# A change to a kernel

A Trainium2 kernel in Tile for eight cores. Each change is traced through the code before it is run; then its result is given, and at the end why.

## The inputs

From the reference program:

~~~python
D_MODEL = 1024
BATCH = 1
SEQ = 1024
DEPTH = 1
D_ATTN = D_MODEL // 2
HEAD_DIM_A = 64
N_HEADS_A = D_ATTN // HEAD_DIM_A
DILATED_BRANCHES = ((128, 1), (512, 4), (2048, 16))
BAND_BLOCK = 128
D_MLSTM = D_MODEL // 2
N_HEADS_M = 4
HEAD_DIM_M = D_MLSTM // N_HEADS_M
CONV_WIDTH = 4
MLSTM_CHUNK = 128
D_MIX = D_ATTN + D_MLSTM
PROJ_WIDTHS = (D_ATTN, D_ATTN, D_ATTN, D_MLSTM, D_MLSTM, D_MLSTM, N_HEADS_M, N_HEADS_M)
N_EXPERTS = 32
TOP_K = 4
D_EXPERT = D_MODEL
SWIGLU_LIMIT = 7.0
SWIGLU_ALPHA = 1.702
MOE_BLOCK = 128
DEEPNORM_ALPHA = (2 * DEPTH) ** 0.25
DEEPNORM_BETA = (8 * DEPTH) ** -0.25
LN_EPS = 1e-5
RMS_EPS = 1e-6
kernel_name = "hymba_dilated_mlstm_moe_deepnorm"
~~~

The reference program's inputs, by name, type and shape, before any split over the cores:

~~~text
x: bfloat16 [1, 1024, 1024]
w_in: bfloat16 [1, 1024, 3080]
conv_w: bfloat16 [1, 4, 512]
conv_b: bfloat16 [1, 512]
w_mq: bfloat16 [1, 4, 128, 128]
w_mk: bfloat16 [1, 4, 128, 128]
b_igate: bfloat16 [1, 4]
b_fgate: bfloat16 [1, 4]
mnorm_g: bfloat16 [1, 512]
w_out: bfloat16 [1, 1024, 1024]
ln1_g: bfloat16 [1, 1024]
ln1_b: bfloat16 [1, 1024]
w_router: bfloat16 [1, 1024, 32]
b_router: bfloat16 [1, 32]
w_gate: bfloat16 [1, 32, 1024, 1024]
b_gate: bfloat16 [1, 32, 1024]
w_up: bfloat16 [1, 32, 1024, 1024]
b_up: bfloat16 [1, 32, 1024]
w_down: bfloat16 [1, 32, 1024, 1024]
b_down: bfloat16 [1, 32, 1024]
ln2_g: bfloat16 [1, 1024]
ln2_b: bfloat16 [1, 1024]
~~~

## The kernel

This version passes the check below. Parts that the changes do not touch are left out, as marked.

~~~python
import numpy as np
import concourse.bass as bass
from concourse import mybir
from concourse.replica_groups import PhysicalAddress, get_dma_mask_from_physical, logical_to_physical_core_id
BF = mybir.dt.bfloat16
F32 = mybir.dt.float32
U32 = mybir.dt.uint32
I32 = mybir.dt.int32
CAP = 256
SYNC = mybir.DependencyInfo(mybir.DependencyClass.Sync, mybir.DependencyReason.SCHED_ONLY)
ALU = mybir.AluOpType
ACT = mybir.ActivationFunctionType
# ... lines 13 to 37 left out
def _consts():
# ... lines 39 to 54 left out
    perm2 = [(f == 4 * (p % 32) + r) for r in range(4)]
    perm3 = [(f == 8 * (p % 16) + b) for b in range(8)]
    own2 = (np.arange(4)[None, :] == p // 32)
    own3 = (np.arange(8)[None, :] == p // 16)
# ... lines 59 to 67 left out
def kernel(tc, ins, outs):
# ... lines 69 to 78 left out
    pid = nc.partition_id()
    hd = pid // 2
# ... lines 81 to 83 left out
    with tc.sbuf_pool(name="wpool", bufs=4) as wpool, tc.sbuf_pool(name="keep", bufs=1) as keep, tc.sbuf_pool(name="b16", bufs=2) as b16p:
        psc = tc.psum_pool(name="ps", bufs=6)
        psp = psc.__enter__()
        poc = tc.psum_pool(name="po", bufs=2)
        pop = poc.__enter__()
        def ps(dt=F32, shape=None):
            return psp.tile(shape or [128, 512], dt, name="ps", tag="ps")
# ... lines 91 to 94 left out
        idb = idt[:]
# ... lines 96 to 105 left out
        own2 = cb[:, 1568:1572]
        own3 = cb[:, 1572:1580]
        perm2 = cb[:, 1580:2092].rearrange("p (r f) -> p r f", r=4)
        perm3 = cb[:, 2092:3116].rearrange("p (r f) -> p r f", r=8)
        idf = cf[:, 0:128]
        tri_f = cf[:, 128:256]
        ones_f = cf[:, 256:384]
# ... lines 113 to 121 left out
        brt = keep.tile([128, 32], BF, name="brt")
        cols = keep.tile([128, 128], F32, name="cols")
# ... lines 124 to 131 left out
        mx_ = mix.__enter__()
        b2c = tc.sbuf_pool(name="b2", bufs=16)
        b2p = b2c.__enter__()
        f4c = tc.sbuf_pool(name="f4", bufs=2)
        f4p = f4c.__enter__()
        ptp = tc.sbuf_pool(name="ptp", bufs=3)
        ptpool = ptp.__enter__()
        s2c = tc.sbuf_pool(name="s2", bufs=4)
        s2p = s2c.__enter__()
        def b2t(shape, name):
            return b2p.tile(shape, BF, name=name, tag="b2")
# ... lines 143 to 145 left out
        zt = b2t([128, 1024], "zt")
        nc.vector.memset(zt[:], 0.0)
        spin = ps()
        def keep_busy(n, src):
            for i in range(n):
                nc.tensor.matmul(spin[:], src[:, 0:128], src[:, 0:512], start=True, stop=True, skip_group_check=True)
# ... lines 152 to 156 left out
        xT = b16p.tile([128, 8, 1024], BF, name="xT", tag="b16")
        ws = mx_.tile([128, 8, 392], BF, name="ws")
        def wcol(c0, n, o):
            src = w_in[0, :, bass.ds(c0, n)].rearrange("(k p) c -> p k c", p=128)
            nc.sync.dma_start(out=ws[:, :, o:o + n], in_=src, allow_slow_non_contiguous=True)
# ... lines 162 to 165 left out
        wcol(pid * 64, 64, 0)
        wcol(pid * 64 + 512, 64, 64)
        for t in range(4, 8):
            xload(t)
        wcol(hd * 128 + 1536, 128, 256)
        nc.sync.dma_start(out=ws[:, :, 384:392], in_=w_in[0, :, 3072:3080].rearrange("(k p) c -> p k c", p=128), allow_slow_non_contiguous=True)
        for o, nm, k in ((0, "b_gate", 32), (32, "b_up", 32), (64, "b_down", 32), (96, "mnorm_g", 4), (100, "ln1_g", 8), (108, "ln1_b", 8),
                         (116, "conv_w", 4), (120, "conv_b", 1)):
            src = ins[nm][0]
            if len(src.shape) == 2:
                src = src.rearrange("a b -> (a b)")
            nc.scalar.dma_start(out=rows[o:o + k, :], in_=src.rearrange("(k p) -> k p", p=128))
        big = mx_.tile([128, 2], BF, name="big")
        nc.scalar.dma_start(out=big[:, 0:1], in_=ins["b_igate"][0].partition_broadcast(128), allow_slow_non_contiguous=True)
        nc.scalar.dma_start(out=big[:, 1:2], in_=ins["b_fgate"][0].partition_broadcast(128), allow_slow_non_contiguous=True)
        nc.sync.dma_start(out=cb[:, 0:NM], in_=cbf_d[:, 0:NM])
        nc.sync.dma_start(out=cf[:], in_=cf_d[:, :])
        wcol(pid * 64 + 1024, 64, 128)
        wcol(pid * 64 + 2048, 64, 192)
# ... lines 185 to 190 left out
        wr = mx_.tile([128, 8, 32], BF, name="wr")
        nc.sync.dma_start(out=wr[:], in_=ins["w_router"][0].rearrange("(k p) c -> p k c", p=128))
        nc.sync.dma_start(out=brt[:], in_=ins["b_router"][0].partition_broadcast(128))
        nc.sync.dma_start(out=xo[:], in_=x[0, bass.ds(pid * 128, 128), :])
        def xpose(t):
            p = ps(BF, [128, 8, 128])
            for d in range(8):
                nc.tensor.transpose(p[:, d, :], xs[:, t, 128 * d:128 * d + 128], idb)
            (nc.vector.tensor_copy if t % 2 else nc.scalar.copy)(xT[:, :, 128 * t:128 * t + 128], p[:])
        def proj(o, n, h):
            p = ps()
            for d in range(8):
                nc.tensor.matmul(p[0:n, :], ws[:, d, o:o + n], xT[:, d, 512 * h:512 * h + 512], start=d == 0, stop=d == 7)
            return p
        xm = b2t([128, 1028], "xm")
# ... lines 206 to 210 left out
        pcol = ps(BF, [128, 128])
        nc.tensor.transpose(pcol[:], rows[:], idb)
        nc.vector.tensor_copy(cols[:], pcol[:])
        bge = cols[:, 0:32].rearrange("p (e k) -> p e k", e=4)
        bue = cols[:, 32:64].rearrange("p (e k) -> p e k", e=4)
        bde = cols[:, 64:96].rearrange("p (e k) -> p e k", e=4)
        g1c = cols[:, 100:108]
        b1c = cols[:, 108:116]
        qT = b2t([65, 1024], "qT")
        kT = b2t([65, 1024], "kT")
        nc.gpsimd.memset(kT[64:65, :], -1.0)
        nc.gpsimd.memset(qT[64:65, :], 0.0)
        def qkproj(h):
            p = proj(0, 128, h)
            nc.scalar.copy(qT[0:64, 512 * h:512 * h + 512], p[0:64, :])
            nc.vector.tensor_copy(kT[0:64, 512 * h:512 * h + 512], p[64:128, :])
        mxs = mx_.tile([128, 24], BF, name="mxs")
        def s4(tl, r, b0, n):
            return tl[:, bass.ds(r + 512 * b0, n, step=4)]
        def s8(tl, b):
            return tl[:, bass.ds(b, 128, step=8)]
        def score(o, q, k, mask, first):
            nc.tensor.matmul(o, idb, mask, start=first, stop=False, skip_group_check=True)
            nc.tensor.matmul(o, q, k, start=False, stop=True, skip_group_check=True)
        def p1_local(g):
            p = ps(F32, [128, 2, 256])
            for i in range(2):
                b = 2 * g + i
                qb = qT[:, 128 * b:128 * b + 128]
                if b == 0:
                    score(p[:, i, 128:256], qb, kT[:, 0:128], m_cur, True)
                else:
                    score(p[:, i, :], qb, kT[:, 128 * b - 128:128 * b + 128], m_prev_cur, i == 0)
            if g == 0:
                nc.vector.reduce_max(mxs[:, 0:1], p[:, 0, 128:256], axis=AX.X)
                nc.vector.reduce_max(mxs[:, 1:2], p[:, 1, :], axis=AX.X)
            else:
                nc.vector.reduce_max(mxs[:, 2 * g:2 * g + 2], p[:], axis=AX.X)
        def p1_four():
            p = ps(F32, [128, 4, 128])
            for r in range(4):
                score(p[:, r, :], s4(qT, r, 0, 128), s4(kT, r, 0, 128), m_cur, r == 0)
            nc.vector.reduce_max(mxs[:, 8:12], p[:], axis=AX.X)
        def p1_four2(g):
            p = ps(F32, [128, 2, 256])
            for i in range(2):
                r = 2 * g + i
                score(p[:, i, :], s4(qT, r, 1, 128), s4(kT, r, 0, 256), m_prev_cur, i == 0)
            nc.vector.reduce_max(mxs[:, 12 + 2 * g:14 + 2 * g], p[:], axis=AX.X)
        def p1_eight(g):
            p = ps(F32, [128, 4, 128])
            for i in range(4):
                b = 4 * g + i
                score(p[:, i, :], s8(qT, b), s8(kT, b), m_blk, i == 0)
            nc.vector.reduce_max(mxs[:, 16 + 4 * g:20 + 4 * g], p[:], axis=AX.X)
# ... lines 266 to 270 left out
        for w in range(4):
            nc.vector.tensor_scalar(dg[:, w, :], idb, cols[:, 116 + w:117 + w], None, ALU.mult)
        wo = b16p.tile([128, 8, 1024], BF, name="wo", tag="b16")
        nc.sync.dma_start(out=wo[0:64], in_=ins["w_out"][0, 0:512, :].rearrange("(s p) c -> p s c", p=64))
        nc.sync.dma_start(out=wo[64:128], in_=ins["w_out"][0, 512:1024, :].rearrange("(s p) c -> p s c", p=64))
        for tl, nm in ((g1, "ln1_g"), (b1, "ln1_b"), (g2, "ln2_g"), (b2, "ln2_b")):
            nc.sync.dma_start(out=tl[:], in_=ins[nm][0].partition_broadcast(128))
        wts = {}
        def load_w(i, pool, halves=(0, 1)):
            e, nm = i // 3, ("w_gate", "w_up", "w_down")[i % 3]
            if (e, nm) not in wts:
                wts[e, nm] = pool.tile([128, 8, 1024], BF, name="wt", tag="b16" if pool is b16p else "wt")
            return [nc.sync.dma_start(out=wts[e, nm][:, 4 * hf:4 * hf + 4, :],
                                      in_=ins[nm][0, e, 512 * hf:512 * hf + 512, :].rearrange("(k p) c -> p k c", p=128)) for hf in halves]
        for i in range(4):
# ... lines 286 to 321 stand in the diff
        xcT = b2t([128, 1024], "xcT")
        cneg = cols[:, 121:122]
        nc.vector.tensor_scalar(cneg, cols[:, 120:121], -1.0, None, ALU.mult)
        def conv(h):
            hs = slice(512 * h, 512 * h + 512)
            pc = ps()
            for w in range(4):
                nc.tensor.matmul(pc[:], dg[:, w, :], xm[:, 1 + w + 512 * h:1 + w + 512 * h + 512], start=w == 0, stop=w == 3)
            sg = s2p.tile([128, 512], F32, name="sg", tag="s2")
            nc.scalar.activation(sg[:], pc[:], ACT.Exp, scale=-1.0, bias=cneg)
            nc.scalar.activation(sg[:], sg[:], ACT.Ln, bias=1.0)
            nc.scalar.activation(sg[:], sg[:], ACT.Exp, scale=-1.0)
            nc.vector.scalar_tensor_tensor(xcT[:, hs], pc[:], cols[:, 120:121], sg[:], ALU.add, ALU.mult)
        vT = b2t([128, 1024], "vT")
        def vproj(h):
            p = proj(128, 128, h)
            nc.scalar.copy(vT[:, 512 * h:512 * h + 512], p[:])
        va = mx_.tile([128, 3, 8, 128], BF, name="va")
# ... lines 340 to 358 stand in the diff
        wcol_ = mx_.tile([128, 8], F32, name="wcol_")
# ... lines 360 to 372 stand in the diff
            nc.vector.tensor_tensor_scan(Bb[:, 4 * h:4 * h + 4, :].rearrange("p c t -> p (c t)"), pbb[:].rearrange("p c t -> p (c t)"),
# ... lines 374 to 384 stand in the diff
                    nc.vector.scalar_tensor_tensor(Xh[:, c, :], mTf, bj[:, 4 * h + c:4 * h + c + 1], Bb[:, 4 * h + c, :], ALU.add, ALU.subtract)
                c0 = 1 if h == 0 else 0
                nc.gpsimd.tensor_tensor(Rh[:, c0:4, :], Bend[:, 4 * h + c0 - 1:4 * h + 3].unsqueeze(2).to_broadcast([128, 4 - c0, 128]), Bb[:, 4 * h + c0:4 * h + 4, :], ALU.subtract)
                Xs.append(Xh)
# ... lines 389 to 421 stand in the diff
            (nc.scalar.copy if h else nc.vector.tensor_copy)(qT[64:65, 512 * h:512 * h + 512], p[0:1, :])
        po = [pop.tile([128, 512], F32, name=f"po{h}", tag="po") for h in range(2)]
        opened = [True, True]
        def pv(h, o, vt, pt):
            nc.tensor.matmul(o, vt, pt, start=opened[h], stop=False, skip_group_check=True)
            opened[h] = False
        units = []
        for b in range(8):
            n = 256 if b < 7 else 128
            units.append((kT[:, 128 * b:128 * b + 128], qT[:, 128 * b:128 * b + n], mT_cur_next[:, 0:n], va[:, 0, b, :],
                          [(128 * b + 128 * i, 1) for i in range(n // 128)], n))
        for b in range(8):
            units.append((s8(kT, b), s8(qT, b), mT_blk, va[:, 2, b, :], b, 128))
        for r in range(4):
            for b in range(2):
                n = 256 if b == 0 else 128
                units.append((s4(kT, r, b, 128), s4(qT, r, b, n), mT_cur_next[:, 0:n], va[:, 1, 2 * r + b, :],
                              [(r + 512 * (b + i), 4) for i in range(n // 128)], n))
        groups = []
        cur, tot = [], 0
        for u in units:
            if tot + u[5] > 512:
                groups.append((cur, tot))
                cur, tot = [], 0
# ... lines 446 to 457 stand in the diff
                        pv(h, po[h][:, bass.ds(outsl, 64, step=8)], vt, pt[:, off + 64 * h:off + 64 * h + 64])
                else:
                    for i, (s0, stp) in enumerate(outsl):
                        pv(s0 // 512, po[s0 // 512][:, bass.ds(s0 % 512, 128, step=stp)], vt, pt[:, off + 128 * i:off + 128 * i + 128])
        qm = b2t([128, 1024], "qm")
        km = b2t([128, 1024], "km")
        kt = b2t([128, 8, 128], "kt")
        def qkm(h):
            hs = slice(512 * h, 512 * h + 512)
            p = ps()
            nc.tensor.matmul(p[:], wmqk[:, 0, :], xcT[:, hs], start=True, stop=True)
            nc.scalar.mul(qm[:, hs], p[:], 128.0 ** -0.5)
            p = ps()
            nc.tensor.matmul(p[:], wmqk[:, 1, :], xcT[:, hs], start=True, stop=True)
            nc.vector.tensor_copy(km[:, hs], p[:])
            p = ps(F32, [128, 4, 128])
# ... lines 474 to 482 stand in the diff
                    nc.tensor.matmul(pm[:, g, :], wom[:, d, 128 * g:128 * g + 128], xTo[:, d, :], start=d == 0, stop=d == 7)
            tho = s2p.tile([128, 4, 128], F32, name="tho", tag="s2")
# ... lines 485 to 521 stand in the diff
            for c in range(4 * h, min(7, 4 * h + 4)):
                if c == 0:
# ... lines 524 to 551 stand in the diff
                nc.tensor.matmul(p[:, c % 4, :], vm[:, c, :], PT[:, c, :], start=c % 4 == 0, stop=c == 0, skip_group_check=True)
                if c:
                    nc.tensor.matmul(p[:, c % 4, :], Cb[:, c, :], qs[:, c, :], start=False, stop=True, skip_group_check=True)
            pv_ = p[:].rearrange("p c t -> p (c t)")
            dn = s2p.tile([64, 512], F32, name="dn", tag="s2")
            nc.scalar.activation(dn[:], pv_[64:128], ACT.Abs)
            nc.scalar.activation(dn[:], dn[:], ACT.Ln, bias=eps30[:])
# ... lines 559 to 570 stand in the diff
            nc.tensor.matmul(warm[:], idb, snd[:, 0:512], start=True, stop=True, skip_group_check=True)
        rcv = b2t([128, 8, 128], "rcv")
        with tc.collective(replica_groups=GROUPS, shared_outs=[rcv[:]], sems=1) as cc:
            inc = cc.remote_dma_broadcast_einops(rcv[:], snd[:].rearrange("p (s t) -> p s t", s=8), remote_sem=cc.sems[0],
                                                 rearrange="R p S t -> S p R t")
            cc.wait_inc(cc.sems[0], inc, acquire=[rcv[:]])
        epsr = mx_.tile([128, 1], F32, name="epsr")
        nc.vector.memset(epsr[:], 1e-6)
        sq = b2t([128, 8, 128], "sq")
        sqi = nc.vector.tensor_tensor(sq[64:128], rcv[64:128], rcv[64:128], ALU.mult)
        hz = nc.sync.dma_start(out=hall[1024:1280, :].rearrange("(t p) c -> p t c", p=128), in_=zt[:].unsqueeze(1).to_broadcast([128, 2, 1024]))
        zeros = [nc.sync.dma_start(out=ypart[hh][0:1024, :].rearrange("(t p) c -> p t c", p=128), in_=zt[:, 0:512].unsqueeze(1).to_broadcast([128, 8, 512]))
                 for hh in range(2)]
        for dma in [hz] + zeros:
            tc.add_manual_dep(dma.ins, sqi.ins.name, SYNC, reason="the exchange of the features goes first")
        pss = ps(F32, [128, 4, 128])
        for h in range(4):
            for i in range(2):
                nc.tensor.matmul(pss[:, h, :], ones_o[64:128, :], sq[64:128, 2 * h + i, :], start=(h == 0 and i == 0), stop=i == 1, skip_group_check=True)
        for i in range(5):
            nc.tensor.matmul(warm[:], idb, rcv[:, 0:4, :], start=True, stop=True, skip_group_check=True)
        rs = b2t([128, 4, 128], "rs")
        rsl = s2p.tile([128, 4, 128], F32, name="rsl", tag="s2")
        nc.scalar.activation(rsl[64:128], pss[64:128], ACT.Ln, bias=epsr[64:128])
        nc.scalar.activation(rs[64:128], rsl[64:128], ACT.Exp, scale=-0.5)
# ... lines 596 to 602 stand in the diff
        hT = f4t([128, 8, 128], "hT")
        z = f4t([128, 1024], "z")
        for h in range(2):
            hs = slice(512 * h, 512 * h + 512)
            py = ps()
            for s in range(8):
                nc.tensor.matmul(py[:], rc2[:, s, :], wo[:, s, hs], start=s == 0, stop=s == 7)
            nc.vector.scalar_tensor_tensor(z[:, hs], xo[:, hs], ALPHA, py[:], ALU.mult, ALU.add)
            nc.vector.bn_stats(st1[:, h, :], z[:, hs])
            pt_ = ps(F32, [128, 4, 128])
            for d in range(4):
                nc.tensor.transpose(pt_[:, d, :], z[:, 512 * h + 128 * d:512 * h + 128 * d + 128], idf)
            nc.scalar.copy(hT[:, 4 * h:4 * h + 4], pt_[:])
        load_w(4, b16p, (0,))
        pl = ps(F32, [128, 32])
        for d in range(8):
            nc.tensor.matmul(pl[:], hT[:, d, :], gwr[:, d, :], start=d == 0, stop=d == 7)
# ... lines 620 to 622 left out
        nc.scalar.activation(rstd1[:], mv1[:, 1:2], ACT.Ln, bias=epsl[:])
        nc.scalar.activation(rstd1[:], rstd1[:], ACT.Exp, scale=-0.5)
# ... lines 625 to 627 left out
        nc.vector.scalar_tensor_tensor(zg1[:], z[:], mv1[:, 0:1], g1[:], ALU.subtract, ALU.mult)
        lg = mx_.tile([128, 32], F32, name="lg")
        nc.vector.scalar_tensor_tensor(lg[:], cg[:], nmu[:], pl[:], ALU.mult, ALU.add)
        nc.vector.scalar_tensor_tensor(lg[:], lg[:], rstd1[:], cbr[:], ALU.mult, ALU.add)
        for h in range(2):
            hs = slice(512 * h, 512 * h + 512)
            nc.vector.scalar_tensor_tensor(hb[:, hs], zg1[:, hs], rstd1[:], b1[:, hs], ALU.mult, ALU.add)
# ... lines 635 to 639 left out
        last_exp = nc.scalar.activation(ex[:], lg[:], ACT.Exp, bias=nm[:])
# ... lines 641 to 646 left out
        with tc.issue_after(last_g.ins):
            nc.vector.scalar_tensor_tensor(hres[:], zg1[:], rstd1[:], b1[:], ALU.mult, ALU.add)
# ... lines 649 to 651 left out
        s2c.__exit__(None, None, None)
        ptp.__exit__(None, None, None)
        f4c.__exit__(None, None, None)
        b2c.__exit__(None, None, None)
        mix.__exit__(None, None, None)
        poc.__exit__(None, None, None)
        psc.__exit__(None, None, None)
        with tc.sbuf_pool(name="w2", bufs=1) as w2, tc.sbuf_pool(name="moe", bufs=1) as mo, tc.sbuf_pool(name="moe2", bufs=2) as mo2, \
                tc.sbuf_pool(name="sp", bufs=3) as sp, \
                tc.psum_pool(name="psg", bufs=2) as psg, tc.psum_pool(name="psd", bufs=4) as psd, tc.psum_pool(name="pst", bufs=2) as pst:
            NE = (mybir.EngineType.PE, mybir.EngineType.DVE, mybir.EngineType.Activation)
            bias3 = mo.tile([128, 96], F32, name="bias3")
            nc.scalar.copy(bias3[:], cols[:, 0:96])
            nc.scalar.activation(bias3[:, 32:64], cols[:, 32:64], ACT.Identity, bias=1.0)
# ... lines 666 to 683 left out
            def slots(S, pidx, e, h, k0):
                for r in range(8):
                    nc.tensor.matmul(pidx, S[:, r, 128 * h:128 * h + 128], V[:, r, e, :], start=(r == 0 and h == 0), stop=r == 7,
                                     skip_group_check=True)
            def index(sx, ixo, gto, ac, n=2):
                nc.vector.tensor_tensor(ac, sx[:, 0:n, 4], slot_neg[:, 0:n], ALU.mult)
                nc.vector.tensor_tensor(ac, ac, sx[:, 0:n, 0], ALU.add)
                nc.vector.tensor_tensor(sx[:, 0:n, 4], sx[:, 0:n, 1], slot_hi[:, 0:n], ALU.add)
                nc.vector.tensor_tensor(ixo, ac, sx[:, 0:n, 4], ALU.add)
                nc.vector.tensor_tensor(gto, sx[:, 0:n, 2], sx[:, 0:n, 3], ALU.add)
            with tc.collective(replica_groups=GROUPS, shared_outs=[gall[:], hall[0:1024, :]], sems=3) as cc:
                i0 = cc.remote_dma_broadcast_einops(hall[0:1024, 0:256], hb[:, 0:256], remote_sem=cc.sems[2], repeat="R p c -> S (R p) c")
                i1 = cc.remote_dma_broadcast_einops(gall[:], gts[:], remote_sem=cc.sems[0], repeat="R p c -> S p R c")
                i2 = cc.remote_dma_broadcast_einops(hall[0:1024, 256:1024], hb[:, 256:1024], remote_sem=cc.sems[1], repeat="R p c -> S (R p) c")
# ... lines 698 to 700 left out
            nc.vector.tensor_copy(G4[:], gall[:, :, bass.ds(pid * 4, 4)])
# ... lines 702 to 704 left out
            pp = pst.tile([128, 8, 4], F32, name="pp", tag="pst")
            nc.tensor.matmul(pp[:], tri_s, M4[:], start=True, stop=False, skip_group_check=True)
            for r in range(7):
                nc.tensor.matmul(pp[:, r + 1:8, :], ones_b, M4[:, r:r + 1, :].to_broadcast([128, 7 - r, 4]), start=False, stop=r == 6, skip_group_check=True)
# ... lines 709 to 711 left out
            nc.vector.scalar_tensor_tensor(pos[:], pp[:], 1.0, M4[:], ALU.add, ALU.mult)
            nc.vector.tensor_copy(V[:, :, :, 2], G4[:])
            nc.vector.tensor_tensor(V[:, :, :, 3], G4[:], V[:, :, :, 2], ALU.subtract)
            nc.vector.tensor_scalar(cnt[:, 0:4], pcn[:], 1.0, float(CAP), ALU.max, ALU.min)
            nc.vector.reduce_max(cnt[:, 4:5], pcn[:], axis=AX.X)
            def onehot(e, S, r0, r1):
                for r in range(r0, r1):
                    nc.vector.tensor_scalar(S[:, r, :], iota_c, pos[:, r, e:e + 1], None, ALU.is_equal)
            def find(e, S, sx):
                pidx = psd.tile([128, 2, 5], F32, name="pidx", tag="psd")
                for h in range(2):
                    slots(S, pidx[:, h, :], e, h, 0)
# ... lines 724 to 727 left out
            def new_S():
                return sp.tile([128, 8, CAP], BF, name="S"), mo2.tile([128, 2, 5], F32, name="sx")
            def gather(k):
                return nc.gpsimd.indirect_dma_start(out=xg[k][:], out_offset=None, in_=hall[:, :],
                                                    in_offset=bass.IndirectOffsetOnAxis(ap=ix[:, k:k + 1], axis=0))
            def dyn(ap, rr, eng):
                return ap.shape_from_register(rr[eng]) if rr else ap
            def tr(xs_, both=True):
                xgT = mo2.tile([128, 8, CAP], BF, name="xgT")
                evict = []
                for h, xh in enumerate(xs_):
                    p = pst.tile([128, 8, 128], BF, name="pt", tag="pst")
                    for d in range(8):
                        nc.tensor.transpose(p[:, d, :], xh[:, 128 * d:128 * d + 128], idb)
                    evict.append((xgT[:, :, 128 * h:128 * h + 128], p))
                def finish():
                    for o, p in evict:
                        if both:
                            nc.vector.tensor_copy(o[:, 0:4], p[:, 0:4])
                            nc.scalar.copy(o[:, 4:8], p[:, 4:8])
# ... lines 748 to 750 left out
            def gu(W3, bias, t, xgT, W, rr, pre=(), post=()):
                p = psg.tile([128, 2, CAP], F32, name="pg", tag="psg")
                for j in range(2):
                    for d in range(8):
                        nc.tensor.matmul(dyn(p[:, j, 0:W], rr, "PE"), W3(j, t)[:, d], dyn(xgT[:, d, 0:W], rr, "PE"),
                                         start=(j == 0 and d == 0), stop=d == 7, skip_group_check=True)
# ... lines 757 to 759 left out
                nc.vector.tensor_scalar(dyn(g, rr, "DVE"), dyn(p[:, 0, 0:W], rr, "DVE"), bias(0, t), 7.0, ALU.add, ALU.min)
                nc.scalar.activation(dyn(u, rr, "ACT"), dyn(p[:, 1, 0:W], rr, "ACT"), ACT.Identity, bias=bias(1, t))
# ... lines 762 to 764 left out
            def pair(t0, t1, W):
                g, u, s = gw[:, t0:t1, 0:W], uw[:, t0:t1, 0:W], sw[:, t0:t1, 0:W]
# ... lines 767 to 769 left out
            def gate_up(W3, bias, xgT, W, rr, mid=lambda t: None, last=lambda: None):
# ... lines 771 to 773 left out
                for t in range(8):
                    gu(W3, bias, t, xgT, W, rr, pre.get(t, ()), post.get(t, ()))
# ... lines 776 to 779 left out
            def dn(W3, bias, dts, W, rr):
                pd = {}
                def mm(dt, ts):
                    if dt not in pd:
                        pd[dt] = psd.tile([128, 512], F32, name="pd", tag="psd")
                    for t in ts:
                        nc.tensor.matmul(dyn(pd[dt][:, 0:W], rr, "PE"), W3(2, dt)[:, t], dyn(sw[:, t, 0:W], rr, "PE"),
                                         start=t == 0, stop=t == 7)
                def out_(dt):
                    nc.scalar.activation(dyn(yw[:, dt, 0:W], rr, "ACT"), dyn(pd[dt][:, 0:W], rr, "ACT"), ACT.Identity, bias=bias(2, dt))
# ... lines 790 to 797 left out
            def fin(e, c, blocks):
                prev = dve = mul = None
                for h, gcol, icol, ye in blocks:
                    p = pst.tile([128, 4, 128], BF, name="pf", tag="pst")
                    for d in range(4):
                        nc.tensor.transpose(p[:, d, :], yw[:, 4 * c + d, 128 * h:128 * h + 128], idb)
# ... lines 804 to 808 left out
                    sc = nc.gpsimd.indirect_dma_start(out=ypart[c][:, :], out_offset=bass.IndirectOffsetOnAxis(ap=icol, axis=0),
# ... lines 810 to 816 left out
            S0 = sp.tile([128, 8, CAP], BF, name="S")
# ... lines 818 to 826 left out
            with tc.If(nmax > CAP):
                with tc.For_i(0, 24, 1) as k:
                    left = nc.values_load(rem[:].rearrange("o a b -> o (a b)")[:, bass.ds(k, 1)], min_val=-1024, max_val=1024,
                                          skip_runtime_bounds_check_because="a count of the 1024 tokens less a multiple of 128 up to 896")
                    with tc.If(left > 0):
# ... lines 832 to 842 left out
                        S = sp.tile([128, 8, CAP], BF, name="S")
# ... lines 844 to 860 left out
                            p = psg.tile([128, 2, CAP], F32, name="pg", tag="psg")
# ... lines 862 to 881 left out
            def early():
# ... lines 883 to 885 left out
                S, sx = new_S()
# ... lines 887 to 903 left out
            engs = {"PE": nc.tensor, "DVE": nc.vector, "ACT": nc.scalar}
# ... lines 905 to 950 left out
            with tc.collective(replica_groups=GROUPS, shared_outs=[rsum[0][:], rsum[1][:]], shared_ins=[ypart[0][:, :], ypart[1][:, :]], sems=2) as cc:
                incs = []
                for c in range(2):
# ... lines 954 to 958 left out
                    incs.append(cc.remote_dma_broadcast_einops(rsum[c][:], ypart[c][0:1024, :], remote_sem=cc.sems[c],
# ... lines 960 to 1002 left out
            with tc.collective(replica_groups=GROUPS, shared_outs=[oall_[:]], sems=4) as cc:
                for arm in tc.SwitchCoreId([mybir.EngineType.Pool], n=128):
# ... lines 1005 to 1007 left out
                    for c in range(2 if rank else 0):
                        cs = slice(512 * c, 512 * c + 512)
                        cc.remote_dma(oall_[:, rank, cs], ob[:, cs], remote_sem=cc.sems[2 * (rank // 4) + c], pid=pa.pnc, routing_id=pa.rid, dma_engine_mask=mask)
                    if rank == 0:
                        for k in range(4):
                            n = 0
                            for r in range(max(1, 4 * (k // 2)), 4 * (k // 2) + 4):
                                src = logical_to_physical_core_id(arm.logical + r, arm.node_id_4)
# ... lines 1016 to 1020 left out
~~~

## The check

Each version is built for the chip and then run in the instruction-level simulator with its race detector on. The run must end, and the outputs must be finite and agree with the reference within bounds. A version can fail by a data race, a semaphore race, a deadlock, NaN or inf, wrong values, a read of memory that it has not written, or a refusal by the build. The simulator fills memory that was never written with NaN and refuses most reads of bytes that still belong to an earlier tile. Tile gives a tile its slot at its first write; tiles of one tag take their slots in the order in which the code first writes them, while other ready work may be reordered; a deadlock over slots is found when the kernel is built.

## Change 1, to the kernel above

~~~diff
--- before.py
+++ after.py
@@ -286,36 +286,46 @@
             load_w(i, wpool)
         zer = mx_.tile([128, 1], F32, name="zer")
         nc.gpsimd.memset(zer[:], 0.0)
-        def gates():
+        gs = mx_.tile([128, 5, 8], F32, name="gs")
+        gi, lf, gf, t1, lfp = (gs[:, i, :] for i in range(5))
+        bigf = mx_.tile([128, 2], F32, name="bigf")
+        GB = mx_.tile([128, 16], F32, name="GB")
+        bj, G = GB[:, 0:8], GB[:, 8:16]
+        spl = b2t([128, 1024], "spl")
+        T3, T3T, sel = spl[:, 0:48], spl[0:48, 128:256], spl[0:48, 256:272]
+        nc.vector.tensor_copy(bigf[:], big[:])
+        nc.vector.tensor_tensor(sel, idb[0:48, 0:16], idb[0:48, 16:32], ALU.add)
+        nc.vector.tensor_tensor(sel, sel, idb[0:48, 32:48], ALU.add)
+        def gates_pe():
             pg = ps(F32, [128, 8, 8])
             for t in range(8):
                 for d in range(8):
                     nc.tensor.matmul(pg[:, t, :], xT[:, d, 128 * t:128 * t + 128], ws[:, d, 384:392], start=d == 0, stop=d == 7)
-            gi = mx_.tile([128, 8], F32, name="gi")
-            gf = mx_.tile([128, 8], F32, name="gf")
-            bigf = mx_.tile([128, 2], F32, name="bigf")
-            nc.vector.tensor_copy(bigf[:], big[:])
-            nc.vector.tensor_scalar(gi[:], pg[:, :, bass.ds(hd, 1)].squeeze(2), bigf[:, 0:1], None, ALU.add)
-            nc.vector.tensor_scalar(gf[:], pg[:, :, bass.ds(hd + 4, 1)].squeeze(2), bigf[:, 1:2], None, ALU.add)
-            lf = mx_.tile([128, 8], F32, name="lf")
-            t1 = mx_.tile([128, 8], F32, name="t1")
-            nc.vector.scalar_tensor_tensor(t1[:], gf[:], -1.0, gf[:], ALU.mult, ALU.min)
-            nc.scalar.activation(t1[:], t1[:], ACT.Exp)
-            nc.scalar.activation(t1[:], t1[:], ACT.Ln, bias=1.0)
-            nc.vector.scalar_tensor_tensor(lf[:], gf[:], 0.0, t1[:], ALU.min, ALU.subtract)
-            return lf, gi, zer
-        def gates2(lf, gi, zer):
-            pG = ps(F32, [128, 8])
-            nc.tensor.matmul(pG[:], tri_f, lf[:], start=True, stop=False, skip_group_check=True)
-            lfp = mx_.tile([128, 8], F32, name="lfp")
+            return pg
+        def gates_lf(pg):
+            nc.vector.tensor_scalar(gi, pg[:, :, bass.ds(hd, 1)].squeeze(2), bigf[:, 0:1], None, ALU.add)
+            nc.vector.tensor_scalar(gf, pg[:, :, bass.ds(hd + 4, 1)].squeeze(2), bigf[:, 1:2], None, ALU.add)
+            nc.vector.scalar_tensor_tensor(t1, gf, -1.0, gf, ALU.mult, ALU.min)
+            nc.scalar.activation(t1, t1, ACT.Exp)
+            nc.scalar.activation(t1, t1, ACT.Ln, bias=1.0)
+            nc.vector.scalar_tensor_tensor(lf, gf, 0.0, t1, ALU.min, ALU.subtract)
             nc.vector.memset(lfp[:, 0:1], 0.0)
             nc.vector.tensor_tensor_scan(lfp[:, 1:8], lf[:, 0:7], zer[:].to_broadcast([128, 7]), 0.0, ALU.add, ALU.add)
-            nc.tensor.matmul(pG[:], ones_f, lfp[:], start=False, stop=True, skip_group_check=True)
-            G = mx_.tile([128, 8], F32, name="G")
-            nc.vector.tensor_copy(G[:], pG[:])
-            bj = mx_.tile([128, 8], F32, name="bj")
-            nc.vector.tensor_tensor(bj[:], gi[:], G[:], ALU.subtract)
-            return G, bj
+        def gates_sum():
+            pG = ps(F32, [128, 8])
+            nc.tensor.matmul(pG[:], tri_f, lf, start=True, stop=False, skip_group_check=True)
+            nc.tensor.matmul(pG[:], ones_f, lfp, start=False, stop=True, skip_group_check=True)
+            nc.vector.tensor_copy(G, pG[:])
+            nc.vector.tensor_tensor(bj, gi, G, ALU.subtract)
+            r1 = gs[:, 2:4, :].rearrange("p a b -> p (a b)")
+            nc.vector.tensor_copy(T3[:, 0:16], GB[:])
+            nc.vector.tensor_tensor(r1, GB[:], T3[:, 0:16], ALU.subtract)
+            nc.vector.tensor_copy(T3[:, 16:32], r1)
+            nc.vector.tensor_tensor(T3[:, 32:48], r1, T3[:, 16:32], ALU.subtract)
+        def gates_rows():
+            p = ps()
+            nc.tensor.matmul(p[0:48, 0:128], T3, idb, start=True, stop=True)
+            nc.vector.tensor_copy(T3T, p[0:48, 0:128])
         def xproj(h):
             p = proj(256, 128, h)
             nc.scalar.copy(xm[:, 4 + 512 * h:516 + 512 * h], p[:])
@@ -340,19 +350,20 @@
         vm = b2t([128, 8, 128], "vm")
         nc.gpsimd.memset(va[:, :, :, 64:128], 1.0)
         nc.gpsimd.memset(vm[:, :, 64:128], 1.0)
-        def vtok():
+        def vtok_a():
             p1 = ps(BF, [128, 8, 128])
             for t in range(8):
                 nc.tensor.transpose(p1[:, t, :], vT[:, 128 * t:128 * t + 128], idb)
             nc.scalar.copy(va[:, 0, :, 0:64], p1[:, :, 0:64])
-            nc.scalar.copy(vm[:, :, 0:64], p1[:, :, 64:128])
+            return p1
+        def vtok_b():
             p2 = ps(BF, [128, 2, 8, 64])
             for r in range(4):
                 for b in range(2):
                     nc.tensor.transpose(p2[:, 0, 2 * r + b, :], vT[0:64, bass.ds(r + 512 * b, 128, step=4)], idb[0:64, 0:64])
             for b in range(8):
                 nc.tensor.transpose(p2[:, 1, b, :], vT[0:64, bass.ds(b, 128, step=8)], idb[0:64, 0:64])
-            nc.scalar.copy(va[:, 1:3, :, 0:64], p2[:])
+            return p2
         Bb = mx_.tile([128, 8, 128], F32, name="Bb")
         negm = mx_.tile([64, 8, 128], F32, name="negm")
         Bend = mx_.tile([128, 8], F32, name="Bend")
@@ -360,13 +371,12 @@
         dcol = mx_.tile([128, 8], F32, name="dcol")
         Xs, Rs = [], []
         bcs = {}
-        bj_G = []
-        gms = []
         def bc_pe(h):
             bcs[h] = ps(F32, [128, 4, 128]), ps(F32, [128, 4, 128])
-            for src, pp in zip((bj_G[1], bj_G[0]), bcs[h]):
+            for k, pp in enumerate(bcs[h]):
                 for c in range(4):
-                    nc.tensor.matmul(pp[:, c, :], src[:, 4 * h + c:4 * h + c + 1].to_broadcast([128, 128]), idf, start=c == 0, stop=c == 3, skip_group_check=True)
+                    o = 8 * k + 4 * h + c
+                    nc.tensor.matmul(pp[:, c, :], sel[:, o:o + 1].to_broadcast([48, 128]), T3T, start=c == 0, stop=c == 3, skip_group_check=True)
         def bc_dve(h):
             pbb, pGb = bcs[h]
             carry = Bb[:, 3, 127:128] if h else zer[:]
@@ -374,11 +384,11 @@
                                          carry.to_broadcast([128, 512]), 0.0, ALU.max, ALU.max)
             nc.vector.scalar_tensor_tensor(negm[:, 4 * h:4 * h + 4, :], pGb[0:64], -1.0, Bb[0:64, 4 * h:4 * h + 4, :], ALU.mult, ALU.subtract)
         def bpost():
-            bj = bj_G[1]
             nc.vector.tensor_copy(Bend[:], Bb[:, :, 127])
             nc.vector.tensor_tensor(wcol_[:], bj[:], Bend[:], ALU.subtract)
             nc.vector.tensor_tensor(dcol[:, 1:8], Bend[:, 0:7], Bend[:, 1:8], ALU.subtract)
-            for h in range(2):
+        def bpost2(hh):
+            for h in (hh,):
                 Xh = s2p.tile([128, 4, 128], F32, name="X", tag="s2")
                 Rh = s2p.tile([128, 4, 128], F32, name="R", tag="s2")
                 for c in range(4):
@@ -389,33 +399,20 @@
                 Rs.append(Rh)
         eps30 = mx_.tile([64, 1], F32, name="eps30")
         nc.vector.memset(eps30[:], 1e-30)
-        for g in range(4):
-            p1_local(g)
-        p1_four()
-        p1_four2(0)
-        vproj(0)
-        p1_four2(1)
-        p1_eight(0)
-        vproj(1)
-        p1_eight(1)
-        lf = gates()
         rh2 = mx_.tile([128, 8, 4], BF, name="rh2")
-        nc.vector.tensor_tensor(rh2[:], mxs[:, 8:16].unsqueeze(2).to_broadcast([128, 8, 4]), own2.unsqueeze(1).to_broadcast([128, 8, 4]), ALU.mult)
         rh3 = mx_.tile([128, 8, 8], BF, name="rh3")
-        nc.vector.tensor_tensor(rh3[:], mxs[:, 16:24].unsqueeze(2).to_broadcast([128, 8, 8]), own3.unsqueeze(1).to_broadcast([128, 8, 8]), ALU.mult)
-        pmx = ps(F32, [128, 2, 8])
-        for r in range(4):
-            for b in range(2):
-                nc.tensor.matmul(pmx[:, 0, 4 * b:4 * b + 4], perm2[:, r, :], rh2[:, 4 * b + r, :], start=r == 0 and b == 0, stop=r == 3, skip_group_check=True)
-        for b in range(8):
-            nc.tensor.matmul(pmx[:, 1, :], perm3[:, b, :], rh3[:, b, :], start=False, stop=b == 7, skip_group_check=True)
-        vtok()
-        xproj(0)
         mt = mx_.tile([128, 8], F32, name="mt")
         mtb = mx_.tile([128, 8], BF, name="mtb")
-        nc.vector.tensor_tensor(mt[:], mxs[:, 0:8], pmx[:, 0, :], ALU.max)
-        nc.vector.tensor_tensor(mtb[:], mt[:], pmx[:, 1, :], ALU.max)
-        for h in range(2):
+        def rowmax():
+            pmx = ps(F32, [128, 2, 8])
+            for r in range(4):
+                for b in range(2):
+                    nc.tensor.matmul(pmx[:, 0, 4 * b:4 * b + 4], perm2[:, r, :], rh2[:, 4 * b + r, :], start=r == 0 and b == 0, stop=r == 3, skip_group_check=True)
+            for b in range(8):
+                nc.tensor.matmul(pmx[:, 1, :], perm3[:, b, :], rh3[:, b, :], start=False, stop=b == 7, skip_group_check=True)
+            nc.vector.tensor_tensor(mt[:], mxs[:, 0:8], pmx[:, 0, :], ALU.max)
+            nc.vector.tensor_tensor(mtb[:], mt[:], pmx[:, 1, :], ALU.max)
+        def maxrow(h):
             p = ps()
             for b in range(4):
                 nc.tensor.matmul(p[0:1, 128 * b:128 * b + 128], mtb[:, 4 * h + b:4 * h + b + 1], idb, start=b == 0, stop=b == 3, skip_group_check=True)
@@ -446,12 +443,16 @@
             cur.append((u, tot))
             tot += u[5]
         groups.append((cur, tot))
-        def p2_group(cur, tot):
+        def S(g):
+            cur, tot = groups[g]
             p = ps()
             for (kk, qq, mm, vt, outsl, n), off in cur:
                 score(p[:, off:off + n], kk, qq, mm, off == 0)
             pt = ptpool.tile([128, 512], BF, name="pt")
             nc.scalar.activation(pt[:, 0:tot], p[:, 0:tot], ACT.Exp, scale=0.125)
+            groups[g] = cur, pt
+        def PV(g):
+            cur, pt = groups[g]
             for (kk, qq, mm, vt, outsl, n), off in cur:
                 if isinstance(outsl, int):
                     for h in range(2):
@@ -474,9 +475,9 @@
             for c in range(4):
                 nc.tensor.matmul(p[:, c, :], xcT[:, 512 * h + 128 * c:512 * h + 128 * c + 128], wmqk[:, 1, :], start=c == 0, stop=True, skip_group_check=True)
             nc.scalar.copy(kt[:, 4 * h:4 * h + 4, :], p[:])
-        def ogate():
-            xTo = b2t([128, 8, 128], "xTo")
-            nc.gpsimd.tensor_copy(xTo[:], xT[:, :, bass.ds(pid * 128, 128)])
+        xTo = b2t([128, 8, 128], "xTo")
+        gm = b2t([128, 8, 128], "gm")
+        def ogate_pe():
             pm = ps(F32, [128, 4, 128])
             for g in range(4):
                 for d in range(8):
@@ -485,37 +486,27 @@
             nc.scalar.activation(tho[:], pm[:], ACT.Exp, scale=-1.0)
             nc.scalar.activation(tho[:], tho[:], ACT.Ln, bias=1.0)
             nc.scalar.activation(tho[:], tho[:], ACT.Exp, scale=-1.0)
-            gm = b2t([128, 8, 128], "gm")
+            return tho
+        def ogate_mul(tho):
             for g in range(4):
                 for i in range(2):
-                    nc.gpsimd.tensor_scalar(gm[64:128, 2 * g + i, :], tho[64 * i:64 * i + 64, g, :], cols[64 * i:64 * i + 64, 96 + g:97 + g], None, ALU.mult)
-            return gm
+                    nc.vector.tensor_scalar(gm[64:128, 2 * g + i, :], tho[64 * i:64 * i + 64, g, :], cols[64 * i:64 * i + 64, 96 + g:97 + g], None, ALU.mult)
+        vw = b2t([128, 8, 128], "vw")
         E = b2t([128, 8, 128], "E")
         rq = b2t([128, 8, 128], "rq")
-        def erq():
-            for h in range(2):
-                c0 = 1 if h == 0 else 0
-                nc.scalar.activation(E[:, 4 * h:4 * h + 4, :], Xs[h][:], ACT.Exp)
-                nc.scalar.activation(rq[:, 4 * h + c0:4 * h + 4, :], Rs[h][:, c0:4, :], ACT.Exp)
-        steps = {
-            0: (lambda: xproj(1), lambda: conv(0)),
-            1: (lambda: conv(1), lambda: bj_G.extend(gates2(*lf)), lambda: bc_pe(0)),
-            2: (lambda: bc_dve(0), lambda: bc_pe(1), lambda: gms.append(ogate())),
-            3: (lambda: qkm(0), lambda: bc_dve(1)),
-            4: (lambda: bpost(), lambda: qkm(1)),
-            5: (lambda: erq(),),
-        }
-        for gi_, (cur, tot) in enumerate(groups):
-            p2_group(cur, tot)
-            for f in steps.get(gi_, ()):
-                f()
-        nc.scalar.activation(wcol_[:], wcol_[:], ACT.Exp)
-        nc.scalar.activation(dcol[:, 1:8], dcol[:, 1:8], ACT.Exp)
-        vw = b2t([128, 8, 128], "vw")
-        nc.gpsimd.tensor_tensor(vw[:], vm[:], wcol_[:].unsqueeze(2).to_broadcast([128, 8, 128]), ALU.mult)
+        def weights():
+            nc.scalar.activation(wcol_[:], wcol_[:], ACT.Exp)
+            nc.scalar.activation(dcol[:, 1:8], dcol[:, 1:8], ACT.Exp)
+            nc.gpsimd.tensor_tensor(vw[:], vm[:], wcol_[:].unsqueeze(2).to_broadcast([128, 8, 128]), ALU.mult)
+        def erq(h):
+            c0 = 1 if h == 0 else 0
+            nc.scalar.activation(E[:, 4 * h:4 * h + 4, :], Xs[h][:], ACT.Exp)
+            nc.scalar.activation(rq[:, 4 * h + c0:4 * h + 4, :], Rs[h][:, c0:4, :], ACT.Exp)
         C = f4t([128, 8, 128], "C")
         Cb = b2t([128, 8, 128], "Cb")
-        for h in range(2):
+        qs = b2t([128, 8, 128], "qs")
+        PT = b2t([128, 8, 128], "PT")
+        def state(h):
             p = ps(F32, [128, 4, 128])
             for c in range(4 * h, min(7, 4 * h + 4)):
                 nc.tensor.matmul(p[:, c % 4, :], kt[:, c, :], vw[:, c, :], start=c % 4 == 0, stop=True, skip_group_check=True)
@@ -524,28 +515,31 @@
                     nc.vector.tensor_copy(C[:, 1, :], p[:, 0, :])
                 else:
                     nc.vector.scalar_tensor_tensor(C[:, c + 1, :], C[:, c, :], dcol[:, c:c + 1], p[:, c % 4, :], ALU.mult, ALU.add)
-        nc.gpsimd.tensor_copy(Cb[:, 1:8], C[:, 1:8])
-        qs = b2t([128, 8, 128], "qs")
-        nc.vector.tensor_tensor(qs[:, 1:8], rq[:, 1:8], qm[:].rearrange("p (c t) -> p c t", c=8)[:, 1:8], ALU.mult)
-        PT = b2t([128, 8, 128], "PT")
-        for h in range(2):
+            a, b = (1, 5) if h == 0 else (5, 8)
+            nc.scalar.copy(Cb[:, a:b], C[:, a:b])
+        def qscale(h):
+            a, b = (1, 4) if h == 0 else (4, 8)
+            nc.gpsimd.tensor_tensor(qs[:, a:b], rq[:, a:b], qm[:].rearrange("p (c t) -> p c t", c=8)[:, a:b], ALU.mult)
+        def intra(h):
             p = ps(F32, [128, 4, 128])
             for c in range(4 * h, 4 * h + 4):
                 nc.tensor.matmul(p[:, c % 4, :], km[:, 128 * c:128 * c + 128], qm[:, 128 * c:128 * c + 128], start=c % 4 == 0, stop=True, skip_group_check=True)
             nc.vector.tensor_tensor(PT[:, 4 * h:4 * h + 4], p[:], E[:, 4 * h:4 * h + 4], ALU.mult)
         gb_wr = mx_.tile([128, 8, 64], F32, name="gb_wr")
         gwr = gb_wr[:, :, 0:32]
-        nc.gpsimd.tensor_tensor(gwr, wr[:], g1c.unsqueeze(2).to_broadcast([128, 8, 32]), ALU.mult)
-        nc.gpsimd.tensor_tensor(gb_wr[:, :, 32:64], wr[:], b1c.unsqueeze(2).to_broadcast([128, 8, 32]), ALU.mult)
-        pgb = ps(F32, [128, 64])
-        for d in range(8):
-            nc.tensor.matmul(pgb[:], ones_f, gb_wr[:, d, :], start=d == 0, stop=d == 7)
         cg = mx_.tile([128, 32], F32, name="cg")
         cbr = mx_.tile([128, 32], F32, name="cbr")
-        nc.vector.tensor_copy(cg[:], pgb[:, 0:32])
-        nc.vector.tensor_tensor(cbr[:], pgb[:, 32:64], brt[:], ALU.add)
+        def router_pool():
+            nc.gpsimd.tensor_tensor(gwr, wr[:], g1c.unsqueeze(2).to_broadcast([128, 8, 32]), ALU.mult)
+            nc.gpsimd.tensor_tensor(gb_wr[:, :, 32:64], wr[:], b1c.unsqueeze(2).to_broadcast([128, 8, 32]), ALU.mult)
+        def router_pe():
+            pgb = ps(F32, [128, 64])
+            for d in range(8):
+                nc.tensor.matmul(pgb[:], ones_f, gb_wr[:, d, :], start=d == 0, stop=d == 7)
+            nc.vector.tensor_copy(cg[:], pgb[:, 0:32])
+            nc.vector.tensor_tensor(cbr[:], pgb[:, 32:64], brt[:], ALU.add)
         snd = b2t([128, 1024], "snd")
-        for h in range(2):
+        def hm_out(h):
             hs = slice(512 * h, 512 * h + 512)
             p = ps(F32, [128, 4, 128])
             for c in range(4 * h, 4 * h + 4):
@@ -559,12 +553,91 @@
             nc.vector.tensor_tensor(dn[:], dn[:], negm[:].rearrange("p c t -> p (c t)")[:, hs], ALU.max)
             nc.scalar.activation(dn[:], dn[:], ACT.Exp, scale=-1.0)
             nc.vector.tensor_tensor(snd[64:128, hs], pv_[0:64], dn[:], ALU.mult)
-        for h in range(2):
+        def la_out(h):
             hs = slice(512 * h, 512 * h + 512)
             la = s2p.tile([64, 512], F32, name="la", tag="s2")
             nc.scalar.activation(la[:], po[h][64:128, :], ACT.Ln)
             nc.scalar.activation(la[:], la[:], ACT.Exp, scale=-1.0)
             nc.vector.tensor_tensor(snd[0:64, hs], po[h][0:64, :], la[:], ALU.mult)
+        assert len(groups) == 10, len(groups)
+        mm_ = tc.manual_schedule(engines={mybir.EngineType.PE, mybir.EngineType.DVE, mybir.EngineType.Activation, mybir.EngineType.Pool})
+        mm_.__enter__()
+        vproj(0)
+        p1_local(0)
+        p1_local(1)
+        p1_local(2)
+        p1_local(3)
+        p1_four()
+        p1_four2(0)
+        p1_four2(1)
+        nc.vector.tensor_tensor(rh2[:], mxs[:, 8:16].unsqueeze(2).to_broadcast([128, 8, 4]), own2.unsqueeze(1).to_broadcast([128, 8, 4]), ALU.mult)
+        p1_eight(0)
+        p1_eight(1)
+        nc.vector.tensor_tensor(rh3[:], mxs[:, 16:24].unsqueeze(2).to_broadcast([128, 8, 8]), own3.unsqueeze(1).to_broadcast([128, 8, 8]), ALU.mult)
+        nc.gpsimd.tensor_copy(xTo[:], xT[:, :, bass.ds(pid * 128, 128)])
+        router_pool()
+        pg = gates_pe()
+        gates_lf(pg)
+        vproj(1)
+        rowmax()
+        gates_sum()
+        p1 = vtok_a()
+        maxrow(0)
+        maxrow(1)
+        gates_rows()
+        p2 = vtok_b()
+        nc.scalar.copy(va[:, 1:3, :, 0:64], p2[:])
+        S(0)
+        nc.scalar.copy(vm[:, :, 0:64], p1[:, :, 64:128])
+        bc_pe(0)
+        bc_dve(0)
+        S(1)
+        PV(0)
+        xproj(0)
+        bc_pe(1)
+        bc_dve(1)
+        S(2)
+        PV(1)
+        xproj(1)
+        bpost()
+        bpost2(0)
+        conv(0)
+        weights()
+        S(3)
+        PV(2)
+        conv(1)
+        erq(0)
+        bpost2(1)
+        S(4)
+        PV(3)
+        qkm(0)
+        tho = ogate_pe()
+        erq(1)
+        S(5)
+        PV(4)
+        qkm(1)
+        qscale(0)
+        state(0)
+        S(6)
+        PV(5)
+        ogate_mul(tho)
+        qscale(1)
+        state(1)
+        S(7)
+        PV(6)
+        intra(0)
+        S(8)
+        PV(7)
+        intra(1)
+        S(9)
+        PV(8)
+        router_pe()
+        PV(9)
+        la_out(0)
+        la_out(1)
+        hm_out(0)
+        hm_out(1)
+        mm_.__exit__(None, None, None)
         dump("snd", snd[:])
         warm = ps()
         for i in range(5):
@@ -596,7 +669,7 @@
         rc2 = b2t([128, 8, 128], "rc2")
         nc.gpsimd.tensor_copy(rc2[0:64], rcv[0:64])
         hm = b2t([128, 8, 128], "hm")
-        nc.vector.tensor_tensor(hm[64:128], rcv[64:128], gms[0][64:128], ALU.mult)
+        nc.vector.tensor_tensor(hm[64:128], rcv[64:128], gm[64:128], ALU.mult)
         nc.vector.tensor_tensor(rc2[64:128].rearrange("p (h i) t -> p h i t", i=2), hm[64:128].rearrange("p (h i) t -> p h i t", i=2),
                                 rs[64:128].unsqueeze(2).to_broadcast([64, 4, 2, 128]), ALU.mult)
         st1 = mx_.tile([128, 2, 6], F32, name="st1")
~~~

### Trace

1. Hunks in order.
 - Gates: `gs`, `GB`, `bigf` in `mx_`; new b2 tile `spl` with `T3`, `T3T`, `sel`; split into `gates_pe`, `gates_lf`, `gates_sum`, `gates_rows`.
 - `vtok` becomes `vtok_a` and `vtok_b`, which return PSUM tiles.
 - `bc_pe` now multiplies bf16 `sel` by `T3T`; `bpost` splits off `bpost2(hh)`.
 - The row-max code becomes `rowmax` and `maxrow`; `p2_group` becomes `S` and `PV`.
 - The output gate splits, its multiply moving from Pool to Vector; `gm` is a kernel-level b2 tile.
 - `weights`, `erq(h)`, `state(h)`, `qscale(h)` (now Pool), `intra(h)`, the router parts, `hm_out` and `la_out` become functions.
 - A `tc.manual_schedule` section over PE, DVE, Activation and Pool calls them all. The reader of `gms[0]` becomes a reader of `gm`.

2. Does `sel` select correctly? `sel = idb[0:48,0:16] + idb[0:48,16:32]`, then plus `idb[0:48,32:48]`. So sel[k,o] is 1 for k = o, o+16 and o+32. For o=0 the rows are 0, 16 and 32; for o=15 they are 15, 31 and 47. `spl` uses columns 0:48, 128:256 and 256:272, which are disjoint. All 48 rows of `sel` are written before any read.

3. Is the three-way split right? `T3[:,0:16]` is bf16(GB), `r1` is the remainder, `T3[:,16:32]` is bf16(r1), and `T3[:,32:48]` is the remainder of that. `r1` is `gs[:, 2:4]`, which overlays `gf` and `t1`. Their last reader is the `lf` line in `gates_lf`, which comes earlier; `gi` (0), `lf` (1) and `lfp` (4) are untouched. Three bf16 terms carry about 24 bits, and PSUM adds in fp32, so the sum matches GB to fp32 rounding.

4. Does `gates_rows` transpose? lhsT is `T3` [128,48], rhs is `idb` [128,128], and the output is [48,128] = T3 transposed. Both operands are bf16 and the output lies within one bank. The copy fills all of `T3T`. In `bc_pe`, K=48, M=128, N=128. With k=0, h=0, c=0, o=0 gives bj of chunk 0. With k=1, h=1, c=3, o=15 gives G of chunk 7. `pbb, pGb = bcs[h]` takes bj first and G second, as the old `zip` did. Only c=0 has start, so the bank's bits are cleared once and columns 128:512 overwrite.

5. Are the ps slots (6) enough when the engines follow code order? `vproj` and the p1 groups hold one each. `pg` ends in `gates_lf`. `p1` lives from `vtok_a` to the `vm` copy; in between come one `maxrow` tile at a time, one for the rows, `p2` and the score tile of S(0). That is at most three live by last use. `bc_pe(0)` comes after `p1`'s last read and takes two, which `bc_dve(0)` ends. `bc_pe(1)` is the same. `qkm` takes them one after another. There is no point where six tiles wait for later instructions, even with `spin` counted.

6. Are the b2 slots (16) enough? First writes come in the order zt, xm, kT, qT, spl, vm, vT, xTo, xcT, vw, E, rq, qm, km, kt, qs, Cb, gm, PT, snd.
 - At `conv(0)`: zt, xm, qT, kT, vm, xTo, xcT; spl ended with `bc_pe(1)` and vT with `vtok_b`.
 - At `qkm(0)`: zt, qT, kT, vm, xTo, xcT, vw, E, rq, qm, km, kt = 12.
 - At `state(0)`: xTo and xcT are gone, qs and Cb are in: 12. At `ogate_mul`: 13.
 - At `intra(0)`: vw, kt and rq are gone, PT is in: 11.
 Whether `dg` or another tile of the left-out lines shares the tag is not shown; three slots remain at the peak, and `dg` ends with `conv(1)` anyway.

7. The s2 tag (4): X0 and R0 live from `bpost2(0)` to `erq(0)`, with one `sg` from each `conv` between, so three. X1, R1 and tho make three up to `erq(1)`. tho ends in `ogate_mul`. la and dn follow singly. ptpool (3): S(g+1) precedes PV(g), so two are live. po has two slots with two tiles.

8. Could a manual order place a reader before its writer?
 - `rowmax` needs rh2, rh3 and mxs, all earlier. `maxrow` writes `qT[64:65]` before S(0), after all p1 reads.
 - `vtok_a` and `vtok_b` follow both `vproj` calls. PV(0) uses `va[:,0]`, copied in `vtok_a`. The `va[:,1:3]` copy comes before S(0), so the blocks of later groups are ready.
 - `conv(0)` w=3 reads xm 4:516, written by `xproj(0)`. `conv(1)` reads up to 1028, written by `xproj(1)`.
 - `bpost` needs Bb[:, :, 127] for all chunks; `bc_dve(1)` is earlier. `weights` follows `bpost` and the `vm` copy.
 - `erq(0)` follows `bpost2(0)`; `erq(1)` follows `bpost2(1)`.

9. The state halves: `state(0)` takes c=0..3, writes C[1..4] and copies Cb 1:5. `state(1)` takes c=4..6, writes C[5..7] and copies Cb 5:8. kt halves come from `qkm(0)` and `qkm(1)`, both earlier. The dcol exponent is in `weights`. `qscale(0)` covers 1:4 and `qscale(1)` covers 4:8; rq and qm halves exist by then. `hm_out` reads Cb and qs only for c≥1, so chunk 0 is never read unwritten.

10. Are the moved operations legal? `qscale` on Pool has SBUF operands only. `ogate_mul` on Vector reads tho and the cols scalar at the same start (0 or 64), so no two inputs start in different quadrants, and writes partitions 64:128, so every gm byte that `hm` reads is written. `Cb` on ScalarE is an SBUF copy. `gates_rows` and `gates_sum` keep PSUM away from Pool. `bc_dve` reads one PSUM tensor per instruction.

11. Accumulation in po: `opened[h]` is consulted at the PV calls, still in order 0..9, so one start per bank; later columns find clear bits and overwrite, then add. `la_out` follows PV(9), and Tile orders readers against the matmuls of a bank. Interleaved score tiles hold separate ps banks, so their starts do not clear po.

12. Names and space: `S` is rebound to a tile only after its last call. `b1` and `b2` are not overwritten, and `a, b` are local. `bj` is an AP and slices normally. In `mx_`, seven 32-byte tiles become 160 + 64 = 224 bytes, the same total. `xT` has its last reader in `xproj(1)`, before `load_w(4, b16p, (0,))` reuses its slot.

13. Weighing: no fault was found in the printed lines. The riskiest new access is the `T3T` broadcast through `sel`, closed by `T3, T3T, sel = spl[:, 0:48], spl[0:48, 128:256], spl[0:48, 256:272]` with the index `o = 8 * k + 4 * h + c`. The remaining risk is a deadlock of the fixed order against instructions before or after the section, or a tile in left-out lines. The forecast is a pass.

Verdict before the run: it passes the check (chance of passing: 80 in 100).

### Result

The version passed the check.

## Why change 1 passed

A near version deadlocked:

~~~text
concourse.bass_interp.DeadlockException: Deadlock detected!
Tile sg_725 (needed by I-726, InstActivation from kernel.py::341) is waiting for a slot of tag 's2' of pool 's2' (bufs=4); all of that tag's slots are held by R_707, R_714, X_706, X_713.
Tile wt_1859 (needed by I-1860, InstDMACopy from kernel.py::283) is waiting for a slot of tag 'wt' (without tag= or offset=, a tile's tag is its name) of pool 'wpool' (bufs=4); all of that tag's slots are held by wt_334, wt_337, wt_340, wt_343.
If the tiles on a line above must be live at the same time, raise bufs= for their tag or give some of them another tag.
[cut]
~~~

From that version to this one:

~~~diff
--- before.py
+++ after.py
@@ -388,5 +388,6 @@
             nc.vector.tensor_tensor(wcol_[:], bj[:], Bend[:], ALU.subtract)
             nc.vector.tensor_tensor(dcol[:, 1:8], Bend[:, 0:7], Bend[:, 1:8], ALU.subtract)
-            for h in range(2):
+        def bpost2(hh):
+            for h in (hh,):
                 Xh = s2p.tile([128, 4, 128], F32, name="X", tag="s2")
                 Rh = s2p.tile([128, 4, 128], F32, name="R", tag="s2")
@@ -600,4 +601,5 @@
         xproj(1)
         bpost()
+        bpost2(0)
         conv(0)
         weights()
@@ -606,4 +608,5 @@
         conv(1)
         erq(0)
+        bpost2(1)
         S(4)
         PV(3)
~~~

The s2 tag is where it could most easily have broken: it has four slots, and `X`, `R`, `sg`, `tho`, `la` and `dn` all take them. The section names the four compute engines in `tc.manual_schedule`; that they keep the code's order inside it is read from the name and from the near version's deadlock.

In the near version `bpost()` looped `for h in range(2)` and wrote X and R for both halves, filling all four slots. The next call, `conv(0)`, needs a slot for `sg`. The half-0 pair is last read in `erq(0)` and the half-1 pair in `erq(1)`, both after `conv(0)` in the fixed order. So `sg` waited for readers queued behind it. The message reports the wait and the holders: `sg_725` waits for tag 's2', held by R_707, R_714, X_706, X_713. The order of the calls supplies the rest. The `wt_1859` line is likely a consequence, since the stalled program never reaches the readers of the held weights.

In this version `bpost2(0)` writes one pair before `conv(0)`, and `bpost2(1)` comes after `erq(0)`. The live count is X0, R0 and one `sg` (three) through both `conv` calls, then X1, R1 and `tho` (three). The old kernel also wrote all four in `bpost`, but at step 4, after both `conv` calls and `ogate`, and without the manual section.

The deciding rule, that a slot frees only after its tile's last use (here a read), is shown by the message and the code.

On a chip. No chip run of this version is shown, and a pass in the simulator leaves that open.

The trace in hindsight. The forecast was right. Step 7 decided it: X0, R0 and one `sg` make three, then X1, R1 and tho, within four slots.

Step 12 holds in "`xT` has its last reader in `xproj(1)`": `nc.gpsimd.tensor_copy(xTo[:]` and `gates_pe` also read it, both earlier in code order.

Step 6 holds in its count at `state(0)`: zt, qT, kT, vm, vw, E, rq, qm, km, kt, qs and Cb are 12.

Step 6 left `dg` and unseen tiles open; the pass settles that doubt and step 13's over the fixed order.

To carry over. When a section's engine order is fixed by hand, count for each pool tag the tiles written but not yet last used at every new first write; a helper that fills all slots must not precede another user of the tag if the last uses that release those slots are queued behind that user.
